# A change to a kernel

A Trainium2 kernel in raw Bass. Each change is traced through the code before it is run; then its result is given, and at the end why.

## The inputs

From the reference program:

~~~python
D_MODEL = 1024
BATCH = 1
SEQ = 512
DEPTH = 2
N_MIXERS = 2
N_GDN_LAYERS = (DEPTH + 1) // 2
N_DIFF_LAYERS = DEPTH // 2
GDN_HEADS = 8
GDN_DK = 128
GDN_DV = 128
GDN_QK = GDN_HEADS * GDN_DK
GDN_V = GDN_HEADS * GDN_DV
GDN_CONV = 4
GDN_CHUNK = 64
GDN_IN = 2 * GDN_QK + 2 * GDN_V + 2 * GDN_HEADS
DIFF_HEADS = 8
DIFF_HD = D_MODEL // (2 * DIFF_HEADS)
DIFF_IN = 3 * D_MODEL
DIFF_Q_BLOCK = 128
ROPE_THETA = 10000.0
FFN_HIDDEN = 2816
FFN_CONV = 3
DEEPNORM_ALPHA = (2.0 * DEPTH) ** 0.25
DEEPNORM_BETA = (8.0 * DEPTH) ** -0.25
LN_EPS = 1e-5
RMS_EPS = 1e-6
kernel_name = "hybrid_gdn_diffattn_convffn_deepnorm"
_drawn_inputs = setup_inputs
def setup_inputs(seed: int = 0) -> dict:
    key = jax.random.key(seed)
    ks = jax.random.split(key, 24)
    f32 = jnp.float32
    nrm = lambda k, shape, s: jax.random.normal(k, shape, f32) * s
    x = jax.random.normal(ks[0], (BATCH, SEQ, D_MODEL), f32)
    offset = jax.random.randint(ks[1], (BATCH, 1), 0, 4096, dtype=jnp.int32)
    positions = offset + jnp.arange(SEQ, dtype=jnp.int32)[None, :]
    ng, nd = N_GDN_LAYERS, N_DIFF_LAYERS
    conv_ch = 2 * GDN_QK + GDN_V
    dt = jnp.exp(jax.random.uniform(ks[2], (ng, GDN_HEADS), f32, math.log(1e-3), math.log(1e-1)))
    return {
        "x": x,
        "positions": positions,
        "gdn_w_in": nrm(ks[3], (ng, D_MODEL, GDN_IN), D_MODEL ** -0.5),
        "gdn_conv_w": nrm(ks[4], (ng, GDN_CONV, conv_ch), GDN_CONV ** -0.5),
        "gdn_a_log": jnp.log(jax.random.uniform(ks[5], (ng, GDN_HEADS), f32, 1.0, 16.0)),
        "gdn_dt_bias": dt + jnp.log(-jnp.expm1(-dt)),
        "gdn_norm_w": 1.0 + nrm(ks[6], (ng, GDN_DV), 0.02),
        "gdn_w_out": nrm(ks[7], (ng, GDN_V, D_MODEL), GDN_V ** -0.5 * DEEPNORM_BETA),
        "diff_w_in": nrm(ks[8], (nd, D_MODEL, DIFF_IN), D_MODEL ** -0.5),
        "diff_lam_q1": nrm(ks[9], (nd, DIFF_HD), 0.1),
        "diff_lam_k1": nrm(ks[10], (nd, DIFF_HD), 0.1),
        "diff_lam_q2": nrm(ks[11], (nd, DIFF_HD), 0.1),
        "diff_lam_k2": nrm(ks[12], (nd, DIFF_HD), 0.1),
        "diff_subln_w": 1.0 + nrm(ks[13], (nd, 2 * DIFF_HD), 0.02),
        "diff_w_out": nrm(ks[14], (nd, D_MODEL, D_MODEL), D_MODEL ** -0.5 * DEEPNORM_BETA),
        "ffn_w_up": nrm(ks[15], (DEPTH, D_MODEL, 2 * FFN_HIDDEN), D_MODEL ** -0.5),
        "ffn_conv_w": nrm(ks[16], (DEPTH, FFN_CONV, 2 * FFN_HIDDEN), FFN_CONV ** -0.5),
        "ffn_conv_b": nrm(ks[17], (DEPTH, 2 * FFN_HIDDEN), 0.01),
        "ffn_w_down": nrm(ks[18], (DEPTH, FFN_HIDDEN, D_MODEL), FFN_HIDDEN ** -0.5 * DEEPNORM_BETA),
        "ln_mix_g": 1.0 + nrm(ks[19], (DEPTH, D_MODEL), 0.02),
        "ln_mix_b": nrm(ks[20], (DEPTH, D_MODEL), 0.01),
        "ln_ffn_g": 1.0 + nrm(ks[21], (DEPTH, D_MODEL), 0.02),
        "ln_ffn_b": nrm(ks[22], (DEPTH, D_MODEL), 0.01),
    }
def setup_inputs(seed=0):
    import zlib
    import numpy as np
    out = dict(_drawn_inputs(seed))
    spreads = {}
    factors = {'gdn_norm_w': 24.165,
     'diff_lam_q1': 34.724,
     'diff_lam_k1': 50.096,
     'diff_lam_k2': 33.04,
     'diff_subln_w': 24.876,
     'ffn_conv_b': 8.0,
     'ln_mix_b': 3.1,
     'ln_ffn_b': 3.054,
     'diff_lam_q2': 8.0}
    for name, (base, spread) in spreads.items():
        noise = np.random.default_rng([zlib.crc32(name.encode()), seed]).standard_normal(out[name].shape)
        drawn = base * np.exp(spread * noise) if base else spread * noise
        out[name] = __import__('jax').numpy.asarray(drawn.astype(out[name].dtype))
    for name, factor in factors.items():
        out[name] = (out[name] * factor).astype(out[name].dtype)
    return out
~~~

## The kernel

This version passes the check below. Parts that the changes do not touch are left out, as marked.

~~~python
from contextlib import ExitStack
import itertools
import math
import numpy as np
import concourse.bass as bass
from concourse import mybir
F32 = mybir.dt.float32
F32R = mybir.dt.float32r
BF16 = mybir.dt.bfloat16
I32 = mybir.dt.int32
ALU = mybir.AluOpType
ACT = mybir.ActivationFunctionType
AX = mybir.AxisListType
ds = bass.ds
P = 128
T = 512
NT = T // P
D = 1024
KT = D // P
HEADS = 8
PAIRS = HEADS // 2
HD = 64
# ... lines 23 to 30 left out
SMALL = 2.0 ** -8
LAM_INIT = 0.8 - 0.6 * math.exp(-0.3)
SLOT = 1024
RAW = 2
# ... lines 35 to 43 left out
TURN_BANKS = [OUT_BANKS[1], OUT_BANKS[0], OUT_BANKS[1], OUT_BANKS[2]]
UP_BANKS = [(0, 1, 2, 3), (0, 1, 4, 5)]
POOL_TB = 2
C_GDN_IN = 0
C_GDN_OUT = C_GDN_IN + 4 * HEADS
# ... lines 49 to 57 left out
T_UP = [T_GDN_IN + 4 * HEADS, 0]
T_QK = T_UP[0] + 2 * JT
T_UP[1] = T_QK + 2 * HEADS
BOTH = (0, 1)
# ... lines 62 to 72 stand in the diff
ID, ID_N = numbered(["q1", "q2", "k1", "k2", "v1", "v2", "q norm", "k norm"])
TWO_PI = 2.0 * math.pi
def two_pi_parts():
    rest, parts = TWO_PI, []
# ... lines 77 to 83 left out
def build(nc, a):
    ctx = ExitStack()
    with ctx:
        def sb(name, shape, dt=F32):
            return ctx.enter_context(nc.sbuf_tensor(name, shape, dt))
        def sem(name):
            return ctx.enter_context(nc.semaphore(name))
# ... lines 91 to 104 left out
        ident = sb("ident", [P, P])
        upto = sb("upto", [P, P])
        after = sb("after", [P, P])
        level = sb("level", [P, 7, P])
        level1T = sb("level1T", [P, P])
        ones = sb("ones", [P, P])
        mean_h = sb("mean_h", [P, P])
        swap = sb("swap", [P, P])
        ident_16 = sb("ident_16", [P, P], BF16)
        causal_16 = sb("causal_16", [P, P], BF16)
        beta = sb("beta", [P, NT, HEADS])
# ... lines 116 to 121 stand in the diff
        eps = sb("eps", [P, 3])
        lamv = sb("lamv", [P, 4, HD])
        inv_f = sb("inv_f", [P, 1])
        gb = sb("gb", [P, 2, D])
        bn = sb("bn", [P, NT, 2, 6])
        mv = sb("mv", [P, NT, 2])
# ... lines 128 to 131 left out
        free_at = {"y": y_at, "uh0": uh_at, "ul0": ul_at, "uh": uh_at + HEADS * T * 4, "ul": ul_at + HEADS * T * 4}
        def place(region, slot, name, shape, dt=F32):
            return nc.alloc_sbuf_tensor_at(name, shape, dt, offset=free_at[region] + slot * slot_bytes)
        rows = place("uh", 0, "rows", [P, 5, P])
        w_ab = place("uh", 2, "w_ab", [P, KT, 2 * HEADS])
# ... lines 137 to 142 stand in the diff
        acc_a = place("y", 0, "acc_a", [P, 2, T])
        acc_b = place("y", 2, "acc_b", [P, 2, T])
        qT, kT, vT, gT = ([place("y", 4 * e + i, f"{n}T{e}", [P, T]) for e in BOTH] for i, n in enumerate("qkvg"))
        sq_q = place("uh", 13, "sq_q", [P, T])
        sq_k = place("ul", 13, "sq_k", [P, T])
# ... lines 148 to 156 stand in the diff
        rope1 = [place("uh", 2 + i, f"rope1{i}", [P, T]) for i in range(2)]
        rope2 = [place("uh", 4 + i, f"rope2{i}", [P, T]) for i in range(2)]
        qz = [place("uh", 6 + i, f"qz{i}", [P, T]) for i in range(2)]
        kr = place("uh", 8, "kr", [P, T])
        vh = place("uh", 9, "vh", [P, NT, P])
        Eb = [[place("ul", 2 * i + c, f"Eb{i}{c}", [P, T]) for c in range(2)] for i in range(2)]
# ... lines 163 to 181 left out
        bank = [ctx.enter_context(nc.psum_tensor(f"bank{i}", [P, T], F32)) for i in range(8)]
        def X(e, i):
            return bank[2 + 3 * e + i]
        raw_loaded = [sem(f"raw_loaded{i}") for i in range(RAW)]
        hi_ready, lo_ready, chunk_done = sem("hi_ready"), sem("lo_ready"), sem("chunk_done")
        bank_read = [sem("bank_read0"), sem("bank_read1")]
# ... lines 188 to 193 stand in the diff
        x_hi_ready = sem("x_hi_ready")
        vec_turned, vec_ready = sem("vec_turned"), sem("vec_ready")
        ab_psum, ab_dve, ab_act = sem("ab_psum"), sem("ab_dve"), sem("ab_act")
        rope_dve, rope_act = sem("rope_dve"), sem("rope_act")
        lam_dve, lam_act = sem("lam_dve"), sem("lam_act")
        in_act, in_dve, in_sums = sem("in_act"), sem("in_dve"), sem("in_sums")
        d_pe, d_dve, d_act, d_pool = sem("d_pe"), sem("d_dve"), sem("d_act"), sem("d_pool")
        tb_done, ln_act, ln_dve, ln_pool = sem("tb_done"), sem("ln_act"), sem("ln_dve"), sem("ln_pool")
        f_act, f_dve = sem("f_act"), sem("f_dve")
        v_psum, v_out = sem("v_psum"), sem("v_out")
        wab_act, wab_dve, abT_act = sem("wab_act"), sem("wab_dve"), sem("abT_act")
        t_pe, t_dve, t_act, v_head = sem("t_pe"), sem("t_dve"), sem("t_act"), sem("v_head")
        rot_pe, rope_pool, rope_head = sem("rot_pe"), sem("rope_pool"), sem("rope_head")
        n_sq, n_sum, n_std, n_dve = sem("n_sq"), sem("n_sum"), sem("n_std"), sem("n_dve")
# ... lines 208 to 211 left out
        def wait_done(eng, stage, tb, half):
            kind, count = DONE[stage, tb, half]
            eng.wait_ge(tb_done if kind == "half" else chunk_done, count)
# ... lines 215 to 218 left out
        def gcw(j, t):
            return vec[:, 4, ds(j * 24 + t, 1)]
        gdn_nw = vec[:, 0, 88:89]
        att_nw = vec[:, 0, 89:90]
        neg_lam = small[:, 4:5]
        att_w = small[:, 5:6]
# ... lines 225 to 230 stand in the diff
            return w[:, ds(col, P)].rearrange("(k p) n -> p k n", p=P)
        def split_hi(act, base, it, r):
            s = (base + r) % WS
            act.wait_ge(raw_loaded[(base + r) % RAW], 16 * ((base + r) // RAW + WS // RAW * it + 1))
            if not (isinstance(it, int) and base + WS * it + r < WS):
                act.wait_ge(chunk_done, base + WS * it + r - WS + 1)
            nc.scalar.activation(w_hi[:, s, :], raw[:, (base + r) % RAW, :], ACT.Copy).then_inc(hi_ready, 1)
        def split_lo(dve, base, it, r):
            s = (base + r) % WS
            dve.wait_ge(hi_ready, base + WS * it + r + 1)
            nc.vector.tensor_tensor(w_lo[:, s, :], raw[:, (base + r) % RAW, :], w_hi[:, s, :].bitcast(F32),
                                    ALU.subtract).then_inc(lo_ready, 1)
        def hold_hi(act, c, free):
            act.wait_ge(raw_loaded[c % RAW], 16 * (c // RAW + 1))
            act.wait_ge(*free)
            nc.scalar.activation(chunk_at(c)[0][:, :], raw[:, c % RAW, :], ACT.Copy).then_inc(hi_ready, 1)
# ... lines 247 to 259 left out
        def _(sp):
            def load(base, it, r, src, first=False):
# ... lines 262 to 264 left out
                dst = raw[:, (base + r) % RAW, 0:nk * nn].rearrange("p (k n) -> p k n", k=nk)
                sp.dma_start(dst, src).then_inc(raw_loaded[(base + r) % RAW], 16)
            def load_gdn(it, r, first=False):
                tile = ORDER[r % 4] * HEADS + r // 4
                load(C_GDN_IN, 2 * it, r, tile_of(w_gdn, (2 * it + tile) * P), first)
            def load_rows(c, w, k, n=D, col=0):
                load(c, 0, 0, w[k * P:(k + 1) * P, col:col + n].rearrange("(k p) n -> p k n", p=P))
# ... lines 272 to 306 left out
            assert n[0] == N_PARAMS + 3
            def load_gb(i):
                names = ("ln_mix_g", "ln_mix_b") if i % 2 == 0 else ("ln_ffn_g", "ln_ffn_b")
                if i > 0:
                    sp.wait_ge(ln_dve, LN_N * i)
# ... lines 312 to 324 stand in the diff
            load_down(0)
            for k in range(KT):
                load_rows(C_V + k, w_att, k, D, 2 * D)
            with sp.Fori(0, PAIRS) as it:
# ... lines 329 to 336 left out
            for tb in range(NT):
                rows_out = a["out"][0, tb * P:(tb + 1) * P, :]
                if tb < POOL_TB:
                    sp.wait_ge(ln_pool, LP_N * 3 + LP["b", tb])
                    sp.dma_start(rows_out, x_tok[:, tb, :]).then_inc(stored, 16)
# ... lines 342 to 351 left out
        def _(pool):
            m = [0]
            def made(ins):
                m[0] += 1
                ins.then_inc(masks_ready, 1)
                pool.wait_ge(masks_ready, m[0])
            def select(view, op, fill, base, pattern, cm):
                made(nc.gpsimd.affine_select(out=view, in_=view, compare_op=op, fill=fill, base=base,
                                             pattern=pattern, channel_multiplier=cm))
            nc.gpsimd.memset(wab_hi[:, :, :].bitcast(F32), 0.0).then_inc(wab_zero, 1)
            nc.gpsimd.memset(wab_lo[:, :, :].bitcast(F32), 0.0).then_inc(wab_zero, 1)
            made(nc.gpsimd.memset(ident[:, :], 0.0))
            select(ident[:, :], ALU.not_equal, 1.0, 0, [[-1, P]], 1)
            made(nc.gpsimd.memset(ones[:, :], 1.0))
            made(nc.gpsimd.memset(upto[:, :], 1.0))
# ... lines 367 to 372 stand in the diff
                v = level[:, i, :].rearrange("p (b h j) -> p b h j", h=2, j=s)[:, :, 0, :]
                made(nc.gpsimd.memset(v, -1.0))
                select(v, ALU.is_ge, 0.0, -s, [[-2 * s, P // (2 * s)], [0, s]], 1)
                select(v, ALU.is_ge, 0.0, 2 * s - 1, [[2 * s, P // (2 * s)], [0, s]], -1)
            made(nc.gpsimd.memset(level1T[:, :], 0.0))
# ... lines 378 to 388 left out
            def bc(t, h):
                return t[:, :, ds(h, 1)].to_broadcast([P, NT, P])
            def rep(mask):
                return mask.unsqueeze(1).to_broadcast([P, NT, P])
            pool.wait_ge(ab_dve, AB_DVE)
# ... lines 394 to 397 left out
            with pool.Fori(0, PAIRS) as it:
                for e in BOTH:
                    h = 2 * it + e
# ... lines 401 to 419 stand in the diff
                    pool.wait_ge(d_pool, own + POOL_AT["TTa"])
                    nc.gpsimd.tensor_tensor(TT[e][:, :, :], TT[e][:, :, :], rep(ident[:, :]),
                                            ALU.add).then_inc(d_pool, 1)
            def affine(i):
                for tb in range(POOL_TB):
# ... lines 425 to 430 left out
                    nc.gpsimd.tensor_tensor(y, y, gb[:, 1, :], ALU.add).then_inc(ln_pool, 1)
# ... lines 432 to 452 left out
        def _(act):
# ... lines 454 to 468 left out
            def gate(h, e):
                act.wait_ge(chunk_done, 4 * h + 1)
                nc.scalar.activation(gT[e][:, :], bank[0][:, :], ACT.Silu).then_inc(bank_read[0], 1)
            split_hi(act, C_GDN_IN, 0, 2)
            gate(0, 0)
            act.wait_ge(ab_psum, 1)
            nc.scalar.activation(abT[0:2 * HEADS, :], bank[2][0:2 * HEADS, :], ACT.Copy).then_inc(abT_act, 1)
# ... lines 476 to 478 left out
            act.wait_ge(masks_ready, N_MASKS)
            act.wait_ge(params_loaded, 16 * N_PARAMS)
            z, b_in = ab[:, 1, :, 0:HEADS], ab[:, 0, :, HEADS:]
            act.wait_ge(ab_dve, 3)
            nc.scalar.activation(z, z, ACT.Exp, scale=-1.0).then_inc(ab_act, 1)
            nc.scalar.activation(ab[:, 1, :, HEADS:], b_in, ACT.Exp, scale=-1.0).then_inc(ab_act, 1)
# ... lines 485 to 491 stand in the diff
                                 ACT.Exp).then_inc(ab_act, 1)
            act.wait_ge(lam_dve, 2)
            nc.scalar.activation(small[:, 2:4], small[:, 0:2], ACT.Exp).then_inc(lam_act, 1)
            def tap(h, r):
                act.wait_ge(chunk_done, 4 * h + r + 1)
                act.wait_ge(in_act, 1 + IA_N * h + (IA["q silu"] if r == 3 else 0))
                nc.scalar.activation(scr[:, r % 2, :], bank[r % 2][:, :], ACT.Copy,
                                     scale=gcw(3, (r - 1) * 8 + h)).then_inc(in_act, 1)
            def silu(h, e, r):
                dst = (qT, kT, vT)[r - 1][e]
                wait_read(act, r, 2 * h + r // 2)
                nc.scalar.activation(dst[:, :], scr[:, r % 2, :], ACT.Silu).then_inc(in_act, 1)
                if r < 3:
                    act.wait_ge(in_act, 1 + IA_N * h + IA["qk"[r - 1] + " silu"])
                    nc.scalar.activation(sq_qk[r - 1][:, :], dst[:, :], ACT.Square).then_inc(in_act, 1)
            def norm_ln(h, e, i):
                act.wait_ge(in_sums, 2 * h + i + 1)
                nc.scalar.activation(sq_qk[i][:, :], X(e, i)[:, :], ACT.Ln, bias=bias_rms).then_inc(in_act, 1)
            def norm_exp(h, i):
                act.wait_ge(in_act, 1 + IA_N * h + IA["qk"[i] + " ln"])
                nc.scalar.activation(sq_qk[i][:, :], sq_qk[i][:, :], ACT.Exp, scale=-0.5).then_inc(in_act, 1)
            def step(h, e, more):
                def v3(b):
# ... lines 515 to 523 stand in the diff
                split_hi(act, C_GDN_IN, h, 6)
                if more:
                    gate(h + 1, 1 - e)
                split_hi(act, C_GDN_IN, h, 7)
# ... lines 528 to 536 left out
                nc.scalar.activation(S_V[e][:, 1, :], X(e, 1)[:, 0:P], ACT.Copy).then_inc(d_act, 1)
                pe("w")
                nc.scalar.activation(WN[e][:, :, :], v3(X(e, 0)), ACT.Copy, scale=-1.0).then_inc(d_act, 1)
                if more:
                    silu(h + 1, 1 - e, 2)
                for n in range(1, NT):
                    pe(f"v{n}")
                    nc.scalar.activation(S_V[e][:, 1, :], X(e, 1)[:, n * P:(n + 1) * P], ACT.Copy).then_inc(d_act, 1)
# ... lines 545 to 547 left out
                nc.scalar.activation(PB[e][:, :, :].rearrange("p n t -> p (n t)"), X(e, 2)[:, :],
                                     ACT.Square).then_inc(d_act, 1)
# ... lines 550 to 552 left out
                rms = LT[e][:, :, :].rearrange("p n t -> p (n t)")
                pe("ms")
                nc.scalar.activation(rms, X(e, 0)[:, :], ACT.Ln, bias=bias_rms).then_inc(d_act, 1)
                if more:
                    norm_exp(h + 1, 0)
                    norm_exp(h + 1, 1)
# ... lines 559 to 564 stand in the diff
            tap(0, 2)
            silu(0, 0, 2)
            norm_ln(0, 0, 0)
            norm_ln(0, 0, 1)
            split_hi(act, C_GDN_IN, 0, 5)
# ... lines 570 to 575 stand in the diff
            step(HEADS - 2, 0, True)
            step(HEADS - 1, 1, False)
            def deviation(i, tb):
                act.wait_ge(ln_dve, LN_N * i + LN["mv", tb])
                nc.scalar.activation(std[:, tb:tb + 1], mv[:, tb, 1:2], ACT.Sqrt, bias=bias_ln).then_inc(ln_act, 1)
# ... lines 581 to 622 left out
            def ffn(l):
                def tiles(it):
                    for r in range(4):
# ... lines 626 to 633 left out
                        nc.scalar.activation(acc, b[:, :], ACT.Identity, bias=fcb(l, t),
                                             scale=fcw(l, 2, t)).then_inc(f_act, 1)
# ... lines 636 to 655 left out
            def take(g, kind):
# ... lines 657 to 659 left out
                nc.scalar.activation(qk_raw[kind][:, :], bank[kind][:, :], ACT.Copy,
                                     scale=(HD ** -0.5 if kind == 0 else 1.0)).then_inc(bank_read[kind], 1)
            def step(it, r):
                h = 2 * it + r
                more = not (isinstance(h, int) and h == HEADS - 1)
                def exps(qb):
                    W = (qb + 1) * P
                    for c in range(2):
                        act.wait_ge(t_dve, 1 + h * TD_N + TD["max", qb, c])
                        nc.scalar.activation(Eb[qb % 2][c][:, 0:W], bank[4 + 2 * (qb % 2) + c][:, 0:W], ACT.Exp,
                                             bias=att_col[:, qb % 2, 0, c:c + 1],
                                             accum_out=att_col[:, qb % 2, 1, c:c + 1]).then_inc(t_act, 1)
                def turned_p(qb):
                    W = (qb + 1) * P
# ... lines 674 to 703 left out
                nc.scalar.activation(att_std[:, :], bank[2][:, :], ACT.Sqrt, bias=bias_rms_small,
                                     scale=SMALL * SMALL).then_inc(n_std, 1)
# ... lines 706 to 717 left out
        def _(dve):
# ... lines 719 to 744 left out
            def table(t, shift, k):
# ... lines 746 to 749 left out
                src = ang
                for i, part in enumerate(two_pi_parts()):
# ... lines 752 to 754 left out
                    src = t
# ... lines 756 to 762 left out
            for i in range(5):
                dve.wait_ge(vec_turned, i + 1)
                nr = VEC_ROWS[i]
                nc.vector.tensor_copy(vec[:, i, 0:nr], bank[3 + i][:, 0:nr]).then_inc(vec_ready, 1)
            dve.wait_ge(params_loaded, 16 * N_PARAMS)
            dve.wait_ge(ab_psum, 2)
            nc.vector.tensor_copy(ab[:, 0, :, :], bank[2][:, 0:64].rearrange("p (n h) -> p n h", n=NT)).then_inc(ab_dve, 1)
            dve.wait_ge(ab_dve, 1)
            a_in, z = ab[:, 0, :, 0:HEADS], ab[:, 1, :, 0:HEADS]
            row = heads_row[:, 1, :].unsqueeze(1).to_broadcast([P, NT, HEADS])
            nc.vector.tensor_tensor(a_in, a_in, row, ALU.add).then_inc(ab_dve, 1)
            dve.wait_ge(ab_dve, 2)
# ... lines 775 to 781 stand in the diff
            nc.vector.tensor_tensor(a_in, a_in, z, ALU.add).then_inc(ab_dve, 1)
            dve.wait_ge(ab_dve, 7)
# ... lines 784 to 790 stand in the diff
            ins.then_inc(lam_dve, 1)
            dve.wait_ge(lam_dve, 1)
            nc.vector.tensor_reduce(small[:, 0:2], lamp[:, :, :], AX.X, ALU.add).then_inc(lam_dve, 1)
            dve.wait_ge(lam_act, 1)
            nc.vector.tensor_tensor(small[:, 6:7], small[:, 3:4], small[:, 2:3], ALU.subtract).then_inc(lam_dve, 1)
            dve.wait_ge(lam_dve, 3)
            nc.vector.tensor_scalar(neg_lam, small[:, 6:7], -LAM_INIT, None, ALU.add).then_inc(lam_dve, 1)
            dve.wait_ge(vec_ready, 5)
            nc.vector.tensor_scalar(att_w, att_nw, 1.0 - LAM_INIT, None, ALU.mult).then_inc(lam_dve, 1)
            def tap(h, r, j):
                i, acc, sh = r - 1, scr[:, r % 2, :], j + 1
                name = "qkv"[i]
                if j == 0:
                    dve.wait_ge(in_act, 1 + IA_N * h + IA[name + " tap"])
                else:
                    dve.wait_ge(in_dve, 1 + ID_N * h + ID[f"{name}{j}"])
                ins = nc.vector.scalar_tensor_tensor(acc[:, sh:T], bank[r % 2][:, 0:T - sh], gcw(3 - sh, i * 8 + h),
                                                     acc[:, sh:T], ALU.mult, ALU.add)
                ins.then_inc(in_dve if j < 2 else bank_read[r % 2], 1)
            def norms(h, e):
                for i, name in enumerate("qk"):
                    dve.wait_ge(in_act, 1 + IA_N * h + IA[name + " exp"])
                    x = (qT, kT)[i][e]
                    nc.vector.scalar_tensor_tensor(x[:, :], sq_qk[i][:, :], P ** -0.5 if i == 0 else 1.0, x[:, :],
                                                   ALU.mult, ALU.mult).then_inc(in_dve, 1)
            def step(h, e, more):
                def pe(name):
# ... lines 818 to 825 stand in the diff
                    return mask.unsqueeze(1).to_broadcast([P, NT, P])
                def bc(t):
                    return t[:, :, ds(h, 1)].to_broadcast([P, NT, P])
                def masked(i):
                    pe(f"P{LEVELS[i]}")
                    nc.vector.tensor_tensor(PB[e][:, :, :], v3(X(e, 0)), rep(level[:, i + 1, :]),
                                            ALU.mult).then_inc(d_dve, 1)
                def added(i):
                    s = LEVELS[i]
                    if i < len(LEVELS) - 1:
                        pe(f"T{s}")
                        old = halves(TM[e][:, :, :].rearrange("p n t -> p (n t)"), s, 0)
                        nc.vector.tensor_tensor(old, halves(X(e, 1)[:, :], s, 0), old, ALU.add).then_inc(d_dve, 1)
                    pe(f"TT{s}")
# ... lines 840 to 854 stand in the diff
                pe("vt")
                nc.vector.tensor_tensor(RV[e][:, :, :], v3(X(e, 1)), bc(beta), ALU.mult).then_inc(d_dve, 1)
                split_lo(dve, C_GDN_IN, h, 6)
# ... lines 858 to 932 left out
            def stats(i, tb):
                def own(*key):
# ... lines 935 to 1077 left out
            def step(it, r):
# ... lines 1079 to 1081 left out
                def own(*key):
# ... lines 1083 to 1089 left out
                def mix(qb):
                    W, col = (qb + 1) * P, att_col[:, qb % 2]
# ... lines 1092 to 1155 left out
        def _(pe):
            def turn(j, tb):
                for half in range(2):
                    for q in range(4):
                        k = 4 * half + q
                        ins = nc.tensor.transpose(bank[TURN_BANKS[j][tb][half]][:, q * P:(q + 1) * P],
# ... lines 1162 to 1173 left out
            def unit(i, tb, k, c, K, hi, lo, held, done):
                pe.wait_ge(lo_ready, c + 1)
                tok, (high, low) = slice(tb * P, (tb + 1) * P), chunk_at(c)
                for half in range(2):
# ... lines 1178 to 1180 left out
                    ins = nc.tensor.matmul(out, lo[:, k, tok], high[:, cols], start=False, stop=(k == K - 1))
# ... lines 1182 to 1185 left out
            def block_products(b, s, k, last, cols=slice(0, T)):
# ... lines 1187 to 1190 left out
                ins = nc.tensor.matmul(out, lo, x_hi[:, k, cols], start=False, stop=last)
                if last and cols.stop == T:
                    ins.then_inc(chunk_done, 1)
            def project(h, p0, p1):
                for p in range(p0, p1):
                    r, k = p // KT, p % KT
                    if k == 0:
                        pe.wait_ge(lo_ready, 4 * h + r + 1)
                        pe.wait_ge(bank_read[r % 2], 2 * h + r // 2 + 1)
                    block_products(r % 2, r, k, k == KT - 1)
# ... lines 1201 to 1205 left out
            def step(h, e, more):
                def dve(name):
                    pe.wait_ge(d_dve, D_DVE0 + h * DVE_N + DVE_AT[name])
                def act(name):
                    pe.wait_ge(d_act, 1 + h * ACT_N + ACT_AT[name])
                def pool(name):
                    pe.wait_ge(d_pool, 1 + h * POOL_N + POOL_AT[name])
                def fill(p0, p1):
                    if more:
                        project(h + 1, p0, p1)
                    else:
                        for q in range(p0 * 2 * GDN_AHEAD // (4 * KT), p1 * 2 * GDN_AHEAD // (4 * KT)):
                            if q == 0:
                                pe.wait_ge(bank_read[0], T_UP[0] // 2 + 1)
                                pe.wait_ge(bank_read[1], T_UP[0] // 2 + 1)
                            if q == 1:
                                pe.wait_ge(d_act, 1 + (HEADS - 1) * ACT_N)
                                pe.wait_ge(d_dve, D_DVE0 + (HEADS - 1) * DVE_N)
                            if q == 2 * GDN_AHEAD - 2:
                                pe.wait_ge(d_dve, D_DVE0 + h * DVE_N)
                            mixer_unit(0, q % 2, q // 2)
                def four(i, lhsT, rhs, turn=False):
                    for n in range(NT):
                        out = X(e, i)[:, n * P:(n + 1) * P]
                        if turn:
                            ins = nc.tensor.transpose(out, lhsT(n), ident[:, :])
                        else:
                            ins = nc.tensor.matmul(out, lhsT(n), rhs(n), start=True, stop=True)
                    ins.then_inc(d_pe, 1)
                def part(i, lhsT, rhs, s, h):
                    for n in range(NT):
                        c = slice(n * P, (n + 1) * P)
                        ins = nc.tensor.matmul(halves(X(e, i)[:, c], s, h), lhsT[e][:, n, :], halves(rhs[e][:, n, :], s, h),
                                               start=True, stop=True)
                    ins.then_inc(d_pe, 1)
                def at(t):
# ... lines 1242 to 1274 stand in the diff
                        dve("T0")
                    else:
                        dve(f"T{LEVELS[i - 1]}")
                    four(0, at(LT), at(TM))
# ... lines 1279 to 1295 left out
                S, V = S_V[e][:, 0, :], S_V[e][:, 1, :]
                for n in range(NT):
                    c = slice(n * P, (n + 1) * P)
                    ins = nc.tensor.matmul(X(e, 1)[:, c], TT[e][:, n, :], RV[e][:, n, :], start=True, stop=(n == 0))
                    if n > 0:
                        dve(f"S{n - 1}")
                        ins = nc.tensor.matmul(X(e, 1)[:, c], WN[e][:, n, :], S, start=False, stop=True)
                    ins.then_inc(d_pe, 1)
                    if n == 0:
                        four(0, at(RW), at(TT))
# ... lines 1306 to 1312 stand in the diff
                        nc.tensor.matmul(X(e, 2)[:, c], S, QD[e][:, n, :], start=True, stop=False)
                    act(f"v{n}")
                    if n < NT - 1:
                        nc.tensor.matmul(X(e, 0)[:, c], KD[e][:, n, :], V, start=True, stop=True)
                    nc.tensor.matmul(X(e, 2)[:, c], V, AT[e][:, n, :], start=(n == 0), stop=True).then_inc(d_pe, 1)
                    if n == 1:
                        fill(p, p + 1)
# ... lines 1320 to 1326 stand in the diff
            for cols in (slice(0, T // 2), slice(T // 2, T)):
                if cols.start == 0:
                    pe.wait_ge(lo_ready, 1)
                    pe.wait_ge(bank_read[0], 1)
# ... lines 1331 to 1334 left out
            for k in range(KT):
                nc.tensor.matmul(bank[2][:, :], wab_hi[:, k, :], x_hi[:, k, :], start=(k == 0), stop=False)
                nc.tensor.matmul(bank[2][:, :], wab_hi[:, k, :], x_lo[:, k, :], start=False, stop=False)
                ins = nc.tensor.matmul(bank[2][:, :], wab_lo[:, k, :], x_hi[:, k, :], start=False, stop=(k == KT - 1))
            ins.then_inc(ab_psum, 1)
            pe.wait_ge(params_loaded, 16 * N_PARAMS)
            for i in range(5):
                nr = VEC_ROWS[i]
                nc.tensor.transpose(bank[3 + i][:, 0:nr], rows[0:nr, i, :], ident[0:nr, 0:nr]).then_inc(vec_turned, 1)
            pe.wait_ge(abT_act, 1)
            for i in range(NT):
                ins = nc.tensor.transpose(bank[2][:, 16 * i:16 * i + 16], abT[0:16, i * P:(i + 1) * P],
                                          ident[0:16, 0:16])
            ins.then_inc(ab_psum, 1)
            project(0, KT, 2 * KT)
            pe.wait_ge(masks_ready, N_MASKS)
            pe.wait_ge(ab_dve, 8)
# ... lines 1352 to 1359 stand in the diff
            square_sum(0, 0, 1)
            with pe.Fori(0, PAIRS - 1) as it:
                for e in BOTH:
# ... lines 1363 to 1439 left out
            def project_qk(g, odd, p0, p1):
                for p in range(p0, p1):
                    kind, k = p // KT, p % KT
# ... lines 1443 to 1450 left out
            def step(it, r):
# ... lines 1452 to 1455 left out
                def act(*key):
                    pe.wait_ge(t_act, 1 + h * TA_N + TA[key])
                def fill(p0, p1):
                    if last:
                        for q in range(len(ATT_FILL)):
                            if p0 <= ATT_FILL[q][0] < p1:
                                if q == 0:
                                    pe.wait_ge(bank_read[0], T_UP[1] // 2 + 1)
                                    pe.wait_ge(bank_read[1], T_UP[1] // 2 + 1)
                                if ATT_FILL[q][1:] == (1, 0):
                                    act("exp", 2, 1)
                                mixer_unit(1, *ATT_FILL[q][1:])
                    else:
                        project_qk(h + 1, (r + 1) % 2, p0, p1)
                def scores(qb):
                    W = (qb + 1) * P
# ... lines 1472 to 1478 left out
                def turn(qb):
# ... lines 1480 to 1482 left out
                    for kb_ in range(qb + 1):
                        c = slice(kb_ * P, (kb_ + 1) * P)
                        ins = nc.tensor.transpose(bank[2][:, c], Pm[qb % 2][:, c], ident[:, :])
                    ins.then_inc(t_pe, 1)
                def values(qb):
                    act("PT", qb)
                    for kb_ in range(qb + 1):
                        ins = nc.tensor.matmul(bank[3][:, qb * P:(qb + 1) * P], vh[:, kb_, :],
# ... lines 1491 to 1549 left out
TP, TP_N = numbered([("sc", 0, 0), ("sc", 0, 1), ("sc", 1, 0), ("sc", 1, 1), ("turn", 0), ("sc", 2, 0), ("sc", 2, 1),
                     ("turn", 1), ("sc", 3, 0), ("sc", 3, 1), ("turn", 2), ("turn", 3), "pv"])
RD, RD_N = numbered(["rope2 q", "qz 0", "qz 1", "rope2 k", "kr"])
ND, ND_N = numbered(["oc", "flag", "inv 0", "inv 1", "rw", "o", "hi", "lo"])
D_DVE0 = 1 + DVE_N
# ... lines 1555 to 1562 stand in the diff
    for stage, tb, half in itertools.product(range(5), range(NT), range(2)):
        if half == 1 and tb == NT - 1:
            at[stage, tb, half] = "chunk", last[stage] + 1
        else:
# ... lines 1567 to 1569 left out
DONE = finished()
# ... lines 1571 to 1593 left out
~~~

## The check

Each version is built for the chip and then run in the instruction-level simulator with its race detector on. The run must end, and the outputs must be finite and agree with the reference within bounds. A version can fail by a data race, a semaphore race, a deadlock, NaN or inf, wrong values, a read of memory that it has not written, or a refusal by the build. The simulator fills memory that was never written with NaN and refuses most reads of bytes that still belong to an earlier tile.

## Change 1, to the kernel above

~~~diff
--- before.py
+++ after.py
@@ -62,11 +62,11 @@
 def numbered(keys):
     return {k: i + 1 for i, k in enumerate(keys)}, len(keys)
 LV = [f"{k}{s}" for s in LEVELS for k in ("P", "T", "TT") if (k, s) != ("T", LEVELS[-1])]
-PE_AT, PE_N = numbered(["er", "d", "dT", "kk", "qk", "kt", "lt", "vt"] + LV
+PE_AT, PE_N = numbered(["kk", "qk", "kt", "lt", "vt"] + LV
                        + ["v0", "w", "S0", "v1", "S1", "v2", "S2", "v3", "o", "ms"])
 DVE_AT, DVE_N = numbered(["L", "T0a", "T0", "A", "Rw", "kd", "Rv"] + LV + ["S0", "S1", "S2", "o1", "og", "hi", "lo"])
-ACT_AT, ACT_N = numbered(["er", "DD", "DT", "LT", "v0", "w", "v1", "v2", "v3", "sq", "ln", "rms"])
-POOL_AT, POOL_N = numbered(["GU", "GL", "MB", "mD", "mDT", "qd", "TTa", "TT"])
+ACT_AT, ACT_N = numbered(["DD", "DT", "er", "LT", "v0", "w", "v1", "v2", "v3", "sq", "ln", "rms"])
+POOL_AT, POOL_N = numbered(["qd", "mA", "TTa", "TT"])
 ORDER = (3, 0, 1, 2)
 IA, IA_N = numbered(["q tap", "q silu", "q sq", "k tap", "k silu", "k sq", "q ln", "k ln", "v tap",
                      "q exp", "k exp", "v silu"])
@@ -116,6 +116,9 @@
         gdec = sb("gdec", [P, NT, HEADS])
         bege = sb("bege", [P, NT, HEADS])
         kdecs = sb("kdecs", [P, NT, HEADS])
+        gmid = sb("gmid", [P, NT, HEADS])
+        row_col = sb("row_col", [P, NT, HEADS])
+        neg_col = sb("neg_col", [P, NT, HEADS])
         ab = sb("ab", [P, 2, NT, 2 * HEADS])
         heads_row = sb("heads_row", [P, 2, HEADS])
         small = sb("small", [P, 16])
@@ -137,6 +140,9 @@
         wab_hi = place("uh0", 0, "wab_hi", [P, KT, P], F32R)
         wab_lo = place("uh0", 2, "wab_lo", [P, KT, P], F32R)
         abT = place("uh0", 4, "abT", [P, T])
+        from_mid = place("uh0", 5, "from_mid", [P, P])
+        gcol = place("uh0", 6, "gcol", [P, NT, HEADS])
+        gcol_t = place("uh0", 7, "gcol_t", [P, P])
         ang, turns = place("y", 4, "ang", [P, T]), place("y", 5, "turns", [P, T])
         pos_i = place("y", 6, "pos_i", [P, T], I32)
         lamp = place("y", 7, "lamp", [P, 2, HD])
@@ -148,9 +154,9 @@
         sq_qk = [sq_q, sq_k]
         def pair(name, slot, shape=(P, NT, P)):
             return [place("uh", slot, f"{name}0", list(shape)), place("ul", slot, f"{name}1", list(shape))]
-        GL, GU, MB, ER, DT, DD, LT, TM, TT, RW, RV, QD = (pair(n, i) for i, n in enumerate(
-            ["GL", "GU", "MB", "ER", "DT", "DD", "LT", "TM", "TT", "RW", "RV", "QD"]))
-        PB, WN, KD, AT, LM = GL, GU, MB, DT, DD
+        PB, ROW, KD, ER, DT, DD, LT, TM, TT, RW, RV, QD = (pair(n, i) for i, n in enumerate(
+            ["PB", "ROW", "KD", "ER", "DT", "DD", "LT", "TM", "TT", "RW", "RV", "QD"]))
+        WN, AT, LM = ROW, DT, DD
         S_V = pair("SV", 12, (P, 2, P))
         v_tok = place("y", 0, "v_tok", [P, NT, D])
         qk_raw = [place("uh", i, f"qk_raw{i}", [P, T]) for i in range(2)]
@@ -188,6 +194,7 @@
         x_loaded = [sem(f"x_loaded{i}") for i in range(NT)]
         params_loaded, rope_loaded, stored = sem("params_loaded"), sem("rope_loaded"), sem("stored")
         wab_loaded, wab_zero, gb_loaded = sem("wab_loaded"), sem("wab_zero"), sem("gb_loaded")
+        rows_stored, row_loaded = sem("rows_stored"), sem("row_loaded")
         masks_ready, eps_ready = sem("masks_ready"), sem("eps_ready")
         turned = sem("turned")
         x_split = sem("x_split")
@@ -225,6 +232,7 @@
         bias_rms = eps[:, 0:1]
         bias_ln = eps[:, 1:2]
         bias_rms_small = eps[:, 2:3]
+        rows_dram = nc.dram_tensor("decay_rows", (HEADS, T), F32, kind="Internal").ap()
         w_gdn = a["gdn_w_in"][0]
         w_att = a["diff_w_in"][0]
         def tile_of(w, col):
@@ -312,13 +320,29 @@
                     sp.wait_ge(ln_pool, LP_N * i)
                 for j in range(2):
                     sp.dma_start(gb[:, j, :], a[names[j]][i // 2].partition_broadcast(P)).then_inc(gb_loaded, 16)
+            def load_row(h):
+                if h == 0:
+                    sp.wait_ge(rows_stored, 16 * NT)
+                if h >= 2:
+                    sp.wait_ge(d_pe, 1 + (h - 2) * PE_N + PE_AT["v3"])
+                sp.dma_start(ROW[h % 2][:, :, :].rearrange("p n t -> p (n t)"),
+                             rows_dram[h].partition_broadcast(P)).then_inc(row_loaded, 16)
             load_gb(0)
-            for r in range(RAW, 8):
-                load_gdn(0, r)
-            with sp.Fori(1, PAIRS) as it:
-                for r in range(8):
-                    load_gdn(it, r)
-            for k in range(HEADS):
+            for c in range(RAW, 5):
+                load_gdn(c // 8, c % 8)
+            sp.wait_ge(ab_act, 8)
+            for n in range(NT):
+                sp.dma_start(rows_dram[:, n * P:(n + 1) * P], gcol_t[n * HEADS:(n + 1) * HEADS, :]).then_inc(rows_stored, 16)
+            for c in range(5, 4 * HEADS + 1):
+                if c < 4 * HEADS:
+                    load_gdn(c // 8, c % 8)
+                else:
+                    load_rows(C_GDN_OUT, a["gdn_w_out"][0], 0)
+                if c == 6:
+                    load_row(0)
+                if c % 4 == 0:
+                    load_row(c // 4 - 1)
+            for k in range(1, HEADS):
                 load_rows(C_GDN_OUT + k, a["gdn_w_out"][0], k)
             load_up(0)
             load_gb(1)
@@ -367,6 +391,10 @@
             select(upto[:, :], ALU.is_ge, 0.0, 0, [[1, P]], -1)
             made(nc.gpsimd.memset(after[:, :], 1.0))
             select(after[:, :], ALU.is_gt, 0.0, 0, [[-1, P]], 1)
+            made(nc.gpsimd.memset(from_mid[:, :], 0.0))
+            made(nc.gpsimd.memset(from_mid[P // 2:, :], 1.0))
+            select(from_mid[:, :], ALU.is_ge, 0.0, 0, [[1, P]], -1)
+            select(from_mid[0:P // 2, 0:P // 2], ALU.is_ge, -1.0, 0, [[1, P // 2]], -1)
             made(nc.gpsimd.memset(mean_h[:, :], 1.0 / P))
             made(nc.gpsimd.memset(level[:, :, :], 0.0))
             for i, s in enumerate([1] + LEVELS):
@@ -401,19 +429,13 @@
                     own = 1 + h * POOL_N
                     from_act = 1 + h * ACT_N
                     pool.wait_ge(d_dve, 1 + h * DVE_N)
-                    nc.gpsimd.tensor_tensor(GU[e][:, :, :], rep(upto[:, :]), bc(gdec, h), ALU.mult).then_inc(d_pool, 1)
-                    nc.gpsimd.tensor_tensor(GL[e][:, :, :], rep(after[:, :]), bc(gdec, h), ALU.mult).then_inc(d_pool, 1)
-                    nc.gpsimd.tensor_tensor(MB[e][:, :, :], rep(after[:, :]), bc(beta, h), ALU.mult).then_inc(d_pool, 1)
-                    pool.wait_ge(d_act, from_act + ACT_AT["DD"])
-                    pool.wait_ge(d_pool, own + POOL_AT["MB"])
-                    nc.gpsimd.tensor_tensor(DD[e][:, :, :], DD[e][:, :, :], MB[e][:, :, :],
-                                            ALU.mult).then_inc(d_pool, 1)
-                    pool.wait_ge(d_act, from_act + ACT_AT["DT"])
-                    nc.gpsimd.tensor_tensor(DT[e][:, :, :], DT[e][:, :, :], rep(upto[:, :]),
-                                            ALU.mult).then_inc(d_pool, 1)
+                    pool.wait_ge(d_act, from_act + ACT_AT["er"])
                     pool.wait_ge(in_dve, 1 + ID_N * h + ID["q norm"])
                     nc.gpsimd.tensor_tensor(QD[e][:, :, :], qT[e][:, :].rearrange("p (n t) -> p n t", n=NT),
                                             ER[e][:, :, :], ALU.mult).then_inc(d_pool, 1)
+                    pool.wait_ge(d_dve, D_DVE0 + h * DVE_N + DVE_AT["A"])
+                    nc.gpsimd.tensor_tensor(AT[e][:, :, :], AT[e][:, :, :], rep(upto[:, :]),
+                                            ALU.mult).then_inc(d_pool, 1)
                     pool.wait_ge(d_act, from_act + ACT_AT["LT"])
                     nc.gpsimd.tensor_tensor(TT[e][:, :, :], LT[e][:, :, :], rep(level1T[:, :]),
                                             ALU.mult).then_inc(d_pool, 1)
@@ -485,7 +507,9 @@
             act.wait_ge(ab_act, 1)
             nc.scalar.activation(z, z, ACT.Ln, bias=ones[:, 0:1]).then_inc(ab_act, 1)
             nc.scalar.activation(heads_row[:, 0, :], heads_row[:, 0, :], ACT.Exp).then_inc(ab_act, 1)
-            act.wait_ge(ab_psum, 4)
+            act.wait_ge(ab_dve, 5)
+            nc.scalar.activation(b_in, ab[:, 1, :, HEADS:], ACT.Ln).then_inc(ab_act, 1)
+            act.wait_ge(ab_psum, 6)
             nc.scalar.activation(bege[:, :, :], bank[2][:, 64:96].rearrange("p (n h) -> p n h", n=NT),
                                  ACT.Exp).then_inc(ab_act, 1)
             nc.scalar.activation(kdecs[:, :, :], bank[2][:, 96:128].rearrange("p (n h) -> p n h", n=NT),
@@ -515,9 +539,13 @@
                     return b[:, :].rearrange("p (n t) -> p n t", n=NT)
                 def pe(name):
                     act.wait_ge(d_pe, 1 + h * PE_N + PE_AT[name])
-                for src, i, dst in (("er", 2, ER), ("d", 0, DD), ("dT", 1, DT)):
-                    pe(src)
-                    nc.scalar.activation(dst[e][:, :, :], v3(X(e, i)), ACT.Exp).then_inc(d_act, 1)
+                act.wait_ge(d_dve, 1 + h * DVE_N)
+                act.wait_ge(row_loaded, 16 * h + 16)
+                for dst, col, sign in ((DD, row_col, -1.0), (DT, neg_col, 1.0), (ER, gmid, 1.0)):
+                    for n in range(NT):
+                        ins = nc.scalar.activation(dst[e][:, n, :], ROW[e][:, n, :], ACT.Exp,
+                                                   bias=col[:, n, ds(h, 1)], scale=sign)
+                    ins.then_inc(d_act, 1)
                 silu(h, e, 3)
                 pe("lt")
                 nc.scalar.activation(LT[e][:, :, :], v3(X(e, 0)), ACT.Copy).then_inc(d_act, 1)
@@ -559,6 +587,8 @@
                 act.wait_ge(d_act, 1 + h * ACT_N + ACT_AT["ln"])
                 nc.scalar.activation(rms, rms, ACT.Exp, scale=-0.5).then_inc(d_act, 1)
             split_hi(act, C_GDN_IN, 0, 3)
+            act.wait_ge(ab_psum, 7)
+            nc.scalar.activation(gcol_t[0:NT * HEADS, :], bank[2][0:NT * HEADS, 192:192 + P], ACT.Copy).then_inc(ab_act, 1)
             tap(0, 1)
             silu(0, 0, 1)
             split_hi(act, C_GDN_IN, 0, 4)
@@ -570,6 +600,7 @@
             tap(0, 3)
             norm_exp(0, 0)
             norm_exp(0, 1)
+            act.wait_ge(ab_dve, AB_DVE)
             with act.Fori(0, PAIRS - 1) as it:
                 for e in BOTH:
                     step(2 * it + e, e, True)
@@ -775,7 +806,8 @@
             nc.vector.scalar_tensor_tensor(z, a_in, -1.0, a_in, ALU.mult, ALU.max).then_inc(ab_dve, 1)
             nc.vector.tensor_scalar(a_in, a_in, 0.0, None, ALU.max).then_inc(ab_dve, 1)
             dve.wait_ge(ab_act, 2)
-            nc.vector.tensor_scalar(ab[:, 1, :, HEADS:], ab[:, 1, :, HEADS:], 1.0, None, ALU.add).then_inc(ab_dve, 1)
+            nc.vector.tensor_scalar(ab[:, 1, :, HEADS:], ab[:, 1, :, HEADS:], 1.0, F32_MAX, ALU.add,
+                                    ALU.min).then_inc(ab_dve, 1)
             dve.wait_ge(ab_dve, 5)
             nc.vector.reciprocal(beta[:, :, :], ab[:, 1, :, HEADS:]).then_inc(ab_dve, 1)
             dve.wait_ge(ab_act, 4)
@@ -784,7 +816,12 @@
             nc.vector.scalar_tensor_tensor(gdec[:, :, :], a_in, -1.0,
                                            heads_row[:, 0, :].unsqueeze(1).to_broadcast([P, NT, HEADS]),
                                            ALU.mult, ALU.mult).then_inc(ab_dve, 1)
-            dve.wait_ge(ab_act, 6)
+            dve.wait_ge(ab_act, 7)
+            nc.vector.tensor_copy(gcol[:, :, :], bank[2][:, 128:160].rearrange("p (n h) -> p n h", n=NT)).then_inc(ab_dve, 1)
+            nc.vector.tensor_copy(gmid[:, :, :], bank[2][:, 160:192].rearrange("p (n h) -> p n h", n=NT)).then_inc(ab_dve, 1)
+            dve.wait_ge(ab_dve, 9)
+            nc.vector.tensor_scalar(neg_col[:, :, :], gcol[:, :, :], -1.0, None, ALU.mult).then_inc(ab_dve, 1)
+            nc.vector.tensor_tensor(row_col[:, :, :], gcol[:, :, :], ab[:, 0, :, HEADS:], ALU.subtract).then_inc(ab_dve, 1)
             nc.vector.tensor_tensor(bege[:, :, :], bege[:, :, :], beta[:, :, :], ALU.mult).then_inc(ab_dve, 1)
             for i in range(2):
                 ins = nc.vector.tensor_tensor(lamp[:, i, :], lamv[:, 2 * i, :], lamv[:, 2 * i + 1, :], ALU.mult)
@@ -818,8 +855,8 @@
                     dve.wait_ge(d_pe, 1 + h * PE_N + PE_AT[name])
                 def own(name):
                     dve.wait_ge(d_dve, D_DVE0 + h * DVE_N + DVE_AT[name])
-                def pool(name):
-                    dve.wait_ge(d_pool, 1 + h * POOL_N + POOL_AT[name])
+                def act(name):
+                    dve.wait_ge(d_act, 1 + h * ACT_N + ACT_AT[name])
                 def v3(b):
                     return b[:, :].rearrange("p (n t) -> p n t", n=NT)
                 def rep(mask):
@@ -840,15 +877,17 @@
                     old = halves(TT[e][:, :, :].rearrange("p n t -> p (n t)"), s, 1)
                     nc.vector.tensor_tensor(old, halves(X(e, 2)[:, :], s, 1), old, ALU.add).then_inc(d_dve, 1)
                 pe("kk")
-                pool("mD")
-                nc.vector.tensor_tensor(LM[e][:, :, :], v3(X(e, 0)), DD[e][:, :, :], ALU.mult).then_inc(d_dve, 1)
+                act("DD")
+                nc.vector.scalar_tensor_tensor(LM[e][:, :, :], DD[e][:, :, :], 1.0, v3(X(e, 0)), ALU.min,
+                                               ALU.mult).then_inc(d_dve, 1)
                 own("L")
                 nc.vector.tensor_tensor(TM[e][:, :, :], LM[e][:, :, :], rep(level[:, 0, :]), ALU.mult).then_inc(d_dve, 1)
                 own("T0a")
                 nc.vector.tensor_tensor(TM[e][:, :, :], TM[e][:, :, :], rep(ident[:, :]), ALU.add).then_inc(d_dve, 1)
                 pe("qk")
-                pool("mDT")
-                nc.vector.tensor_tensor(AT[e][:, :, :], v3(X(e, 1)), DT[e][:, :, :], ALU.mult).then_inc(d_dve, 1)
+                act("DT")
+                nc.vector.scalar_tensor_tensor(AT[e][:, :, :], DT[e][:, :, :], 1.0, v3(X(e, 1)), ALU.min,
+                                               ALU.mult).then_inc(d_dve, 1)
                 pe("kt")
                 nc.vector.tensor_tensor(RW[e][:, :, :], v3(X(e, 2)), bc(bege), ALU.mult).then_inc(d_dve, 1)
                 nc.vector.tensor_tensor(KD[e][:, :, :], v3(X(e, 2)), bc(kdecs), ALU.mult).then_inc(d_dve, 1)
@@ -1242,33 +1281,21 @@
                     return lambda n: t[e][:, n, :]
                 def cols(t):
                     return lambda n: t[e][:, n * P:(n + 1) * P]
-                pool("GU")
-                nc.tensor.matmul(X(e, 2)[:, :], ones[:, :], GU[e][:, :, :].rearrange("p n t -> p (n t)"),
-                                 start=True, stop=True).then_inc(d_pe, 1)
-                fill(0, 2)
-                pool("GL")
-                pe.wait_ge(in_act, 1 + IA_N * h + IA["q ln"])
-                nc.tensor.matmul(X(e, 0)[:, :], upto[:, :], GL[e][:, :, :].rearrange("p n t -> p (n t)"),
-                                 start=True, stop=True).then_inc(d_pe, 1)
-                pe.wait_ge(in_act, 1 + IA_N * h + IA["k ln"])
-                four(1, at(GL), lambda n: upto[:, :])
-                fill(2, 5)
-                act("DD")
+                pe.wait_ge(d_dve, 1 + h * DVE_N)
+                fill(0, 8)
                 pe.wait_ge(in_dve, 1 + ID_N * h + ID["k norm"])
                 four(0, cols(kT), cols(kT))
-                act("DT")
                 four(1, cols(kT), cols(qT))
-                act("er")
                 four(2, cols(kT), None, turn=True)
-                fill(5, 9)
+                fill(8, 9)
                 dve("L")
                 four(0, at(LM), None, turn=True)
                 fill(9, 11)
                 dve("A")
                 pe.wait_ge(in_act, 1 + IA_N * h + IA["v silu"])
                 four(1, cols(vT), None, turn=True)
-                fill(11, 13)
-                p = 13
+                fill(11, 12)
+                p = 12
                 for i, s in enumerate(LEVELS):
                     if i == 0:
                         act("LT")
@@ -1306,7 +1333,7 @@
                         fill(p, p + 1)
                         p += 1
                         act("w")
-                        pool("qd")
+                        pool("mA")
                     else:
                         fill(p, p + 1)
                         p += 1
@@ -1320,7 +1347,8 @@
                         p += 1
                         if more:
                             square_sum(h + 1, 1 - e, 1)
-                assert p == 4 * KT
+                fill(p, p + 1)
+                assert p + 1 == 4 * KT
                 act("sq")
                 nc.tensor.matmul(X(e, 0)[:, :], mean_h[:, :], PB[e][:, :, :].rearrange("p n t -> p (n t)"),
                                  start=True, stop=True).then_inc(d_pe, 1)
@@ -1352,8 +1380,14 @@
             g = gdec[:, :, :].rearrange("p n h -> p (n h)")
             nc.tensor.matmul(bank[2][:, 64:96], upto[:, :], g, start=True, stop=True).then_inc(ab_psum, 1)
             nc.tensor.matmul(bank[2][:, 96:128], after[:, :], g, start=True, stop=True).then_inc(ab_psum, 1)
-            project(0, 2 * KT, 3 * KT)
-            pe.wait_ge(ab_act, 6)
+            nc.tensor.matmul(bank[2][:, 128:160], from_mid[:, :], g, start=True, stop=True).then_inc(ab_psum, 1)
+            nc.tensor.matmul(bank[2][:, 160:192], ones[0:P // 2, :], g[0:P // 2, :], start=True, stop=True).then_inc(ab_psum, 1)
+            project(0, 2 * KT, 2 * KT + KT // 2)
+            pe.wait_ge(ab_dve, 10)
+            nc.tensor.transpose(bank[2][0:NT * HEADS, 192:192 + P], gcol[:, :, :].rearrange("p n h -> p (n h)"),
+                                ident[:, :]).then_inc(ab_psum, 1)
+            project(0, 2 * KT + KT // 2, 3 * KT)
+            pe.wait_ge(ab_act, 8)
             pe.wait_ge(vec_ready, 5)
             square_sum(0, 0, 0)
             project(0, 3 * KT, 4 * KT)
@@ -1555,8 +1589,8 @@
 R_DVE0 = 1 + RD_N
 VEC_ROWS = [90, 88, 88, 88, 96]
 N_PARAMS = DEPTH * 4 + 2 + 4 + 2 + 4
-N_MASKS = 2 + 1 + 2 + 2 + 1 + 1 + 3 * 7 + 2 + 2 + 2 + 3
-AB_DVE = 9
+N_MASKS = 2 + 1 + 2 + 2 + 4 + 1 + 1 + 3 * 7 + 2 + 2 + 2 + 3
+AB_DVE = 13
 def finished():
     last = [C_GDN_OUT + HEADS - 1, C_DOWN[0] + JT - 1, C_V + KT - 1, C_ATT_OUT + HEADS - 1, C_DOWN[1] + JT - 1]
     at, n = {}, 0
~~~

### Trace

1. Hunks in order.
- Numbering: `PE_AT` loses er, d, dT; `ACT_AT` starts DD, DT, er; `POOL_AT` becomes qd, mA, TTa, TT.
- New `gmid`, `row_col`, `neg_col`; `from_mid`, `gcol`, `gcol_t` in uh0 slots 5 to 7; pair slot 1 becomes `ROW`, shared with `WN`.
- Semaphores `rows_stored`, `row_loaded`; DRAM `rows_dram`.
- SP: gdn loads unrolled, four row stores, eight broadcast loads.
- Pool: four mask instructions; GU, GL, MB, mD, mDT removed, mA added.
- ACT: Ln of 1+exp(-b), `gcol_t` copy, three decay exps from `ROW`.
- DVE: clamp, four small ops, two `scalar_tensor_tensor`.
- PE: decay matmuls removed, fills moved, two prologue matmuls and a transpose on bank 2. `N_MASKS` +4, `AB_DVE` 13.

2. Is `from_mid` right? Rows 64 to 127 are 1, then kept where j-p >= 0. Rows 0 to 63 are 0, and within columns 0 to 63 become -1 where j < p. The product gives G[t]-G[63] on both sides of the middle. `ones[0:P // 2, :]` against `g[0:P // 2, :]` gives G[63] on all partitions. Four `made` calls match the added 4.

3. Is the algebra kept? `row_col` = gcol - ln(1+exp(-b)) = gcol + ln beta. DD = exp(row_col_i - ROW_j) = beta_i exp(G_i-G_j). DT = exp(ROW_t - gcol_i). ER = exp(gcol_t + G63) = exp(G_t). These equal the old factors on the kept triangle.

4. LM is no longer masked strictly lower. Does the upper half reach T? T0a uses `level[:, 0, :]`, and TTa uses `level1T`. For a later level, P = LM @ TM is masked to rows in the second half and columns in the first half of a 2s block. TM is block diagonal at size s, so each k that contributes lies in the first half, below i. The unmasked entries drop out. AT is masked by Pool with `upto`.

5. Can the other triangle produce inf or NaN? G_i-G_j may exceed 88 over 128 tokens, so ACT can write inf there. The DVE line takes `ALU.min` with 1.0 before the multiply, so inf becomes 1 and the product stays finite. There is no 0 times inf. Kept entries are at most 1, so the clamp does not alter them beyond rounding. An inf does exist briefly in DD or DT. The check names finite outputs, and a stricter per-instruction test remains a risk.

6. Prologue counts. ab_psum: 1, 2, then 64:96 → 3, 96:128 → 4, 128:160 → 5, 160:192 → 6, transpose → 7. ab_act: 1, 2, 3, 4, Ln b → 5, bege → 6, kdecs → 7, gcol_t → 8. ab_dve: clamp 5, reciprocal 6, add 7, gdec 8, gcol 9, gmid 10, neg_col 11, row_col 12, bege 13. All waits match.

7. Bank 2 collisions? ACT reads after ab_psum 6. DVE reads after ab_act 7. The PE transpose comes after ab_dve 10, the ACT copy after ab_psum 7, and `square_sum` after ab_act 8. Each party is serialized. The Trainium skill's PSUM page says a start flag clears written bits and leaves data, so columns already written stay readable.

8. In-place small buffers: ACT writes `b_in` after ab_dve 5. DVE reached that only after ab_act 2, so the Exp read of `b_in` is over. DVE reads it after ab_act 7. `neg_col` and `row_col` wait for gcol with ab_dve 9.

9. Does SP block the prologue? Chunks 2, 3, 4 are issued before `sp.wait_ge(ab_act, 8)`. The ACT copy needs `split_hi` of chunk 3, the PE transpose needs lo_ready 3, and neither needs chunk 5. DVE's placement of `split_lo` for chunk 2 is left out.

10. The four stores: `gcol_t` partitions n*8..n*8+7 hold heads of block n, going to columns n*128. The first broadcast waits 64, the full total of four DMAs.

11. SP loop. c=6 loads row 0; c=8 row 1; c=12 row 2; c=32 the first gdn_out chunk and row 7. Row 2 waits for v3 of head 0, the last read of `WN[0]`. Chunk 12 waits for chunk 10's split, which is in step 1. Row h needs chunk 4h+2 split, done in step h-1, so row h arrives before step h with no cycle. Tile columns for it=3, r=7 come to 23, in range.

12. The DMA page warns about two DMAs in flight sharing one semaphore. Is `row_loaded` such a case? Row 1 is issued after chunk 8's load, which needs chunk 6's split. ACT makes that split after waiting for row 0. In the middle, row 4 follows chunk 18's split in step 3, after row 3 was awaited. At the end, row 7 follows chunk 30's split in step 6, after row 6 was awaited. Never two are in flight.

13. `ROW[0]` lies in slot 1, which `rows` (2560 bytes) also reaches if a slot is 2048. The broadcast follows ab_act 8, after vec_turned 5 through DVE. `ROW[1]` is written during step 0; no printed line uses ul slot 1 then.

14. ACT in step h waits `1 + h * DVE_N`, the end of head h-2, then overwrites DD, DT, ER. The last readers of AT and QD are PE products before "o", and Pool's ER read precedes them through mA. ER is ready before `qd` through the er wait. `WN` overwrites `ROW` only after PE's w product, which follows PE's wait on ACT's LT and so the exps that read `ROW`; the Pool wait on mA orders AT before PE reads it.

15. Removed PE waits "q ln", "k ln": X(e,0) and X(e,1) are now protected by "k norm", which follows both exps and so both logs. X(e,2) is protected by the head h-2 wait.

16. Fills: 0-8, 8-9, 9-11, 11-12, then p=12, one less than before, and the added final fill makes `p + 1 == 4 * KT`. Item 8 still stands after kt and before L, so its bank_read[1] wait keeps its place. Item 31 now follows v3. If ACT waited for that chunk before copying v3 it would hang. The v tap's place is left out, but its number follows "k ln" and precedes "q exp", which is issued after ms ln.

17. Last head: earlier fills need head 6's completion and chunks 32 and 33. Both belong to step 6 on ACT and DVE by the printed split pattern. `GDN_AHEAD` is left out.

18. Operands: each `scalar_tensor_tensor` has one PSUM tensor. The [P,1] bias with a dynamic head resembles `gcw`. Pool touches SBUF only. `F32_MAX` has no printed definition; lines 23 to 30 are left out. The helper `pool` in DVE's step is gone, with no printed user left.

19. Weighing: no printed line shows a fault. The riskiest new access is the broadcast into `ROW`, closed by the v3 wait and by `act.wait_ge(row_loaded, 16 * h + 16)`. The remaining risks are the temporary inf and the unseen order around item 31. The forecast is a pass.

Verdict before the run: it passes the check (chance of passing: 72 in 100).

### Result

The version produced NaN or inf.

~~~text
NonfiniteError: dt.float32@ROW0_75_set:[[512, 128], [1, 128]]_acted has 1348 nonfinite elements, 8.2275390625%
~~~

## Trying a fix

Step 5 found this fault: its brief inf is what the message refuses, 1348 of 128 × 128 results (8.23%) of an activation reading `ROW0`. The DVE `ALU.min` comes too late. The exponent itself must be bounded, in both `DD` and `DT`, before `ACT.Exp`.

~~~diff
--- before.py
+++ after.py
@@ -66,5 +66,5 @@
                        + ["v0", "w", "S0", "v1", "S1", "v2", "S2", "v3", "o", "ms"])
 DVE_AT, DVE_N = numbered(["L", "T0a", "T0", "A", "Rw", "kd", "Rv"] + LV + ["S0", "S1", "S2", "o1", "og", "hi", "lo"])
-ACT_AT, ACT_N = numbered(["DD", "DT", "er", "LT", "v0", "w", "v1", "v2", "v3", "sq", "ln", "rms"])
+ACT_AT, ACT_N = numbered(["arg", "DD", "DT", "er", "LT", "v0", "w", "v1", "v2", "v3", "sq", "ln", "rms"])
 POOL_AT, POOL_N = numbered(["qd", "mA", "TTa", "TT"])
 ORDER = (3, 0, 1, 2)
@@ -542,9 +542,16 @@
                 act.wait_ge(d_dve, 1 + h * DVE_N)
                 act.wait_ge(row_loaded, 16 * h + 16)
-                for dst, col, sign in ((DD, row_col, -1.0), (DT, neg_col, 1.0), (ER, gmid, 1.0)):
+                for dst, col, sign in ((DD, neg_col, 1.0), (DT, row_col, -1.0)):
                     for n in range(NT):
-                        ins = nc.scalar.activation(dst[e][:, n, :], ROW[e][:, n, :], ACT.Exp,
+                        ins = nc.scalar.activation(dst[e][:, n, :], ROW[e][:, n, :], ACT.Relu,
                                                    bias=col[:, n, ds(h, 1)], scale=sign)
-                    ins.then_inc(d_act, 1)
+                ins.then_inc(d_act, 1)
+                act.wait_ge(d_act, 1 + h * ACT_N + ACT_AT["arg"])
+                for dst in (DD, DT):
+                    nc.scalar.activation(dst[e][:, :, :], dst[e][:, :, :], ACT.Exp, scale=-1.0).then_inc(d_act, 1)
+                for n in range(NT):
+                    ins = nc.scalar.activation(ER[e][:, n, :], ROW[e][:, n, :], ACT.Exp,
+                                               bias=gmid[:, n, ds(h, 1)])
+                ins.then_inc(d_act, 1)
                 silu(h, e, 3)
                 pe("lt")
@@ -821,6 +828,6 @@
             nc.vector.tensor_copy(gmid[:, :, :], bank[2][:, 160:192].rearrange("p (n h) -> p n h", n=NT)).then_inc(ab_dve, 1)
             dve.wait_ge(ab_dve, 9)
-            nc.vector.tensor_scalar(neg_col[:, :, :], gcol[:, :, :], -1.0, None, ALU.mult).then_inc(ab_dve, 1)
-            nc.vector.tensor_tensor(row_col[:, :, :], gcol[:, :, :], ab[:, 0, :, HEADS:], ALU.subtract).then_inc(ab_dve, 1)
+            nc.vector.tensor_copy(row_col[:, :, :], gcol[:, :, :]).then_inc(ab_dve, 1)
+            nc.vector.tensor_tensor(neg_col[:, :, :], ab[:, 0, :, HEADS:], gcol[:, :, :], ALU.subtract).then_inc(ab_dve, 1)
             nc.vector.tensor_tensor(bege[:, :, :], bege[:, :, :], beta[:, :, :], ALU.mult).then_inc(ab_dve, 1)
             for i in range(2):
~~~

`ACT.Relu` leaves a nonnegative distance and `ACT.Exp` with scale -1.0 gives at most 1, on both triangles; kept values are unchanged but for rounding at the clamp. `ER` already has a nonpositive exponent. The new count "arg" orders the in-place reads and moves `ACT_N` from 12 to 13, used symbolically where printed; `AB_DVE` stays 13. Remaining risks are literal counts in left-out lines, item 31's unseen order, and a hidden second fault. Chance of passing: 77 in 100.

The patched version passed the check.

The run confirms that no activation result is nonfinite now; the patched version was not run on a chip. It cures the overflow and keeps `ROW`, `from_mid` and the Pool mask. It adds instructions on ACT: eight `ACT.Relu` per head come first, and the "arg" wait holds the exp into `DD` behind those into `DT` too. Both DVE `ALU.min` operations are no longer needed against an inf. No run tested the `DD` and `DT` halves apart.

## Why change 1 failed

The rule comes from the message: every activation result must be finite, also on entries that a later instruction clamps or masks. Before the change, `GL` was masked by `after` before the matmul with `upto`, so each exponent was a sum of nonpositive terms and exp stayed at or below 1.

On a chip, not run, probably only the checker objects: inf, or a saturated large value, would become 1 under the min and be masked by `level` or `upto`.

The trace in hindsight. Step 5 went wrong. It found that "ACT can write inf there", then closed on the DVE clamp and on "The check names finite outputs", leaving "a stricter per-instruction test" as a risk. The size was left at "may exceed 88", though the printed inputs allow an estimate: `gdn_a_log` is the log of a uniform draw up to 16; its exponential is multiplied by a softplus and summed over up to 127 tokens, which can pass 88 for a head with a large draw.

Step 1 listed the removal of `GU` and `GL`, and no step asked what the mask before exp had protected. Step 19 then ranked the `ROW` broadcast as riskiest. The counts of step 6 and the algebra of step 3 hold on recount. The order around item 31, left as a risk in step 16, brought no failure in the run of the patched version.

To carry over. When a change moves a mask or clamp from before an exponential to after it, bound the exponent on the discarded entries from the input ranges, and count an inf in the activation result as a failure of this check even if the next instruction removes it.
